# A change to a kernel

A Trainium2 kernel in raw Bass. Each change is traced through the code before it is run; then its result is given, and at the end why.

## The inputs

From the reference program:

~~~python
D_MODEL = 1024
BATCH = 1
SEQ = 512
DEPTH = 2
HEAD_DIM = 64
EPS = 1e-6
NEG = -1e30
A_HEADS = 8
A_PATTERNS = ((128, 1), (512, 4), (2048, 16))
A_BLOCK = 128
B_HEADS = 4
B_VDIM = 2 * HEAD_DIM
Q_BLOCK = 128
ATT_IN = 3 * A_HEADS * HEAD_DIM + 2 * (2 * B_HEADS * HEAD_DIM) + B_HEADS * B_VDIM
ATT_OUT = A_HEADS * HEAD_DIM + B_HEADS * B_VDIM
C_CHUNK = 128
C_GROUPS = 8
C_WIDTH = 2 * D_MODEL
C_GROUP_DIM = C_WIDTH // C_GROUPS
PEER_HEADS = 8
PEER_NKEYS = 128
PEER_EXPERTS = PEER_NKEYS * PEER_NKEYS
PEER_TOPK = 16
PEER_DKEY = 256
PEER_TOKEN_BLOCK = 128
kernel_name = 'hybrid_dilated_diff_sgu_peer'
_drawn_inputs = setup_inputs
def setup_inputs(seed: int = 0) -> dict:
    key = jax.random.key(seed)
    keys = list(jax.random.split(key, 32))
    ne = (DEPTH + 1) // 2
    no = DEPTH // 2
    def nrm(shape, scale):
        return jax.random.normal(keys.pop(), shape, jnp.float32) * scale
    def gain(shape):
        return 1.0 + nrm(shape, 0.02)
    return {
        'x': nrm((BATCH, SEQ, D_MODEL), 1.0),
        'attn_norm_g': gain((ne, D_MODEL)),
        'attn_w_in': nrm((ne, D_MODEL, ATT_IN), D_MODEL ** -0.5),
        'a_q_gain': gain((ne, HEAD_DIM)),
        'a_k_gain': gain((ne, HEAD_DIM)),
        'b_q_gain': gain((ne, 2, HEAD_DIM)),
        'b_k_gain': gain((ne, 2, HEAD_DIM)),
        'lam_q1': nrm((ne, HEAD_DIM), 0.1),
        'lam_k1': nrm((ne, HEAD_DIM), 0.1),
        'lam_q2': nrm((ne, HEAD_DIM), 0.1),
        'lam_k2': nrm((ne, HEAD_DIM), 0.1),
        'b_sub_gain': gain((ne, B_VDIM)),
        'attn_w_out': nrm((ne, ATT_OUT, D_MODEL), ATT_OUT ** -0.5),
        'sgu_norm_g': gain((no, D_MODEL)),
        'sgu_w_in': nrm((no, D_MODEL, 2 * C_WIDTH), D_MODEL ** -0.5),
        'sgu_v_gain': gain((no, C_WIDTH)),
        'sgu_w_spatial': nrm((no, C_GROUPS, C_CHUNK, C_CHUNK), 0.5 * C_CHUNK ** -0.5),
        'sgu_b_spatial': 1.0 + nrm((no, C_GROUPS, C_CHUNK), 0.1),
        'sgu_w_out': nrm((no, C_WIDTH, D_MODEL), C_WIDTH ** -0.5),
        'ffn_norm_g': gain((DEPTH, D_MODEL)),
        'peer_w_query': nrm((DEPTH, D_MODEL, PEER_HEADS * PEER_DKEY), D_MODEL ** -0.5),
        'peer_sub_keys': nrm((DEPTH, PEER_HEADS, 2, PEER_NKEYS, PEER_DKEY // 2), (PEER_DKEY // 2) ** -0.5),
        'peer_down': nrm((DEPTH, PEER_EXPERTS, D_MODEL), D_MODEL ** -0.5),
        'peer_up': nrm((DEPTH, PEER_EXPERTS, D_MODEL), PEER_HEADS ** -0.5),
    }
def setup_inputs(seed=0):
    import zlib
    import numpy as np
    out = dict(_drawn_inputs(seed))
    spreads = {}
    factors = {'a_q_gain': 4.673, 'a_k_gain': 4.399, 'sgu_norm_g': 3.098, 'sgu_v_gain': 6.929}
    for name, (base, spread) in spreads.items():
        noise = np.random.default_rng([zlib.crc32(name.encode()), seed]).standard_normal(out[name].shape)
        drawn = base * np.exp(spread * noise) if base else spread * noise
        out[name] = __import__('jax').numpy.asarray(drawn.astype(out[name].dtype))
    for name, factor in factors.items():
        out[name] = (out[name] * factor).astype(out[name].dtype)
    return out
~~~

## The kernel

This version passes the check below. Parts that the changes do not touch are left out, as marked.

~~~python
from contextlib import ExitStack
import concourse.bass as bass
from concourse import mybir
F32 = mybir.dt.float32
F32R = mybir.dt.float32r
U32 = mybir.dt.uint32
BF16 = mybir.dt.bfloat16
ALU = mybir.AluOpType
ACT = mybir.ActivationFunctionType
AX = mybir.AxisListType
P = 128
T = 512
TT = T // P
D = 1024
DC = D // P
# ... lines 16 to 25 left out
PH = 8
KEYS = 128
# ... lines 28 to 31 left out
GROUP = 8
GROUPS = KEYS // GROUP
GBLOCK = 32
# ... lines 35 to 38 left out
PQ, PDOWN, PUP = 2 * PH, KEYS, KEYS
SGU_V, SGU_U, SGU_OUT = 16, 16, 16
N_ATT = 0
N_PEER = [ATT_QK + ATT_V + ATT_OUT, 0]
N_SGU = N_PEER[0] + PQ + PDOWN + PUP
N_PEER[1] = N_SGU + SGU_V + SGU_U + SGU_OUT
N_TILES = N_PEER[1] + PQ + PDOWN + PUP
# ... lines 46 to 57 stand in the diff
        if 2 <= v < PUP and v % 2 == 1:
            return True
    return False
LO_ON_DVE = [on_dve(n) for n in range(N_TILES)]
LO_COUNT = [sum(1 for m in range(n + 1) if LO_ON_DVE[m] == LO_ON_DVE[n]) for n in range(N_TILES)]
def build(nc, weight_tiles, down0, down1, up0, up1, x_t, gains, key_t, masks, consts, lam_in, ws_t, b_sp, out_t):
    hid_dram = nc.dram_tensor("hid_scratch", [GROUPS, P, GROUP * TD], F32, kind="Internal").ap()
    gate_dram = nc.dram_tensor("gate_scratch", [GROUPS, P, GATE_BLOCKS, GROUP * GBLOCK], F32, kind="Internal").ap()
    down_rows, up_rows = [down0, down1], [up0, up1]
    with ExitStack() as ctx:
        def sb(name, shape, dt=F32):
            return ctx.enter_context(nc.sbuf_tensor(name, shape, dt))
        def sem(name):
            return ctx.enter_context(nc.semaphore(name))
        xt = sb("residual", [P, DC, T])
# ... lines 73 to 76 left out
        oph = sb("operand_hi", [P, 2, DC, T], F32R)
        opl = sb("operand_lo", [P, 2, DC, T], F32R)
        arena = sb("arena", [P, 16384])
        side = sb("side", [P, 2048])
        pair = sb("pair", [P, 2, T])
# ... lines 82 to 85 left out
        ident, ones, block_ones, iota = cst[:, 0, :], cst[:, 1, :], cst[:, 2, :], cst[:, 3, :]
        ps = ctx.enter_context(nc.psum_tensor("banks", [P, 8, 512], F32))
# ... lines 88 to 91 left out
        hi_split, lo_pool, lo_dve, tiles_done = sem("hi_split"), sem("lo_pool"), sem("lo_dve"), sem("tiles_done")
        down_gathered = [sem(f"down_gathered{b}") for b in range(DOWN_RING)]
        up_gathered = [sem(f"up_gathered{b}") for b in range(UP_RING)]
        consts_loaded, masks_loaded = sem("consts_loaded"), sem("masks_loaded")
        x_loaded = [sem(f"x_loaded{b}") for b in range(2)]
        out_stored = sem("out_stored")
# ... lines 98 to 100 left out
        (n_squared, n_summed, n_totalled, n_mean, n_root, n_inverse, n_scaled, n_hi, n_lo_even, n_lo_odd, n_spread) = (
            sem("norm_" + k) for k in NORM)
        def norm_sems(turn):
# ... lines 104 to 106 left out
            s.scaled, s.hi, s.lo_even, s.lo_odd, s.spread = n_scaled, n_hi, n_lo_even, n_lo_odd, n_spread
            s.was = {k: turn * total for k, total in NORM.items()}
            return s
        an, sn = norm_sems(0), norm_sems(2)
        pn = [norm_sems(1), norm_sems(3)]
# ... lines 112 to 120 stand in the diff
            s.keys_loaded, s.q_copied, s.scored, s.score_copied = (sem(tag + k) for k in ("_keys_loaded", "_q_copied", "_scored", "_score_copied"))
            s.dve, s.top_shifted, s.top_exp, s.routed = (sem(tag + k) for k in ("_dve", "_top_shifted", "_top_exp", "_routed"))
            s.turned, s.turn_copied, s.equals, s.g_scaled, s.experts = (
                sem(tag + k) for k in ("_turned", "_turn_copied", "_equals", "_g_scaled", "_experts"))
            s.gelu_done, s.onehots, s.gate_made, s.gate_copied = (sem(tag + k) for k in ("_gelu_done", "_onehots", "_gate_made", "_gate_copied"))
# ... lines 126 to 131 stand in the diff
            s.gated, s.gated_hi, s.gated_lo, s.added = (sem(tag + k) for k in ("_gated", "_gated_hi", "_gated_lo", "_added"))
            return s
        peer = peer_sems("peer")
        WAS = [{k: layer * total for k, total in PEER.items()} for layer in range(2)]
        (a_squared, a_summed, a_mean, a_root, a_inv, a_qk, v_copied, a_small, a_lam, a_mm) = (
            sem("att_" + k) for k in ("squared", "summed", "mean", "root", "inverse", "qk", "v_copied", "small", "lam", "lam_mm"))
        qk_raw, qk_spread = sem("att_qk_raw"), sem("att_qk_spread")
        (s_made, s_masked, s_exp, s_den, s_weights, s_turned, s_turn_copied, s_pv, s_pv_used) = (
            sem("core_" + k) for k in ("scores", "masked", "exp", "den", "weights", "turned", "turn_copied", "pv", "pv_used"))
        (b_sq, b_sum, b_mean, b_root, b_inv, out_made, b_spread, m_scaled, m_hi, m_lo, att_added) = (
            sem("mix_" + k) for k in ("sq", "sum", "mean", "root", "inv", "out_made", "spread", "scaled", "hi", "lo", "added"))
        (g_ws_loaded, g_ws, g_v, g_vsq, g_vs, g_vroot, g_vscaled, g_u, g_gate, g_tmp, g_y, y_hi, y_lo, g_added) = (
            sem("sgu_" + k) for k in ("ws_loaded", "ws", "v", "vsq", "vs", "vroot", "vscaled", "u", "gate", "tmp", "y", "hi", "lo", "added"))
# ... lines 145 to 177 left out
        def columns_step(pe, n, out, x_hi, x_lo, start=True, stop=True, ready=None):
            b = n % WRING
            wait_lo(pe, n)
            for c in range(DC):
                if ready is not None:
                    ready(c)
                w_hi, w_lo = wh[:, b, c * P:(c + 1) * P], wl[:, b, c * P:(c + 1) * P]
                pe.matmul(out, w_hi, x_hi[:, c, :], start=start and c == 0, stop=False)
                pe.matmul(out, w_hi, x_lo[:, c, :], start=False, stop=False)
                last = pe.matmul(out, w_lo, x_hi[:, c, :], start=False, stop=stop and c == DC - 1)
            last.then_inc(tiles_done, 1)
# ... lines 189 to 260 left out
        turned = arena[:, 15360:16384].rearrange("p (b t) -> p b t", b=2)
# ... lines 262 to 310 left out
        def attention_act(act):
# ... lines 312 to 342 left out
            def exp(u):
# ... lines 344 to 348 left out
                act.activation(exps(u)[:, 0:w], masked[:, u % 2, 0:w], ACT.Exp, bias=nmax[:, u % 2:u % 2 + 1], scale=-1.0,
                               accum_out=den[:, u % 4:u % 4 + 1]).then_inc(s_exp, 1)
# ... lines 351 to 434 left out
        def attention_pe(pe):
# ... lines 436 to 524 left out
            def turn(j):
# ... lines 526 to 598 left out
        def attention_dve(dve):
# ... lines 600 to 628 left out
            def mask_unit(u):
# ... lines 630 to 634 left out
                dve.tensor_tensor_reduce(out=masked[:, u % 2, 0:w], in0=ps[:, u % 2, 0:w],
                                         in1=mask[:, 0 if kind == "A" else 1, T - w:T],
                                         scale=-1.0, scalar=3.0e38, op0=ALU.add, op1=ALU.min,
                                         accum_out=nmax[:, u % 2:u % 2 + 1]).then_inc(s_masked, 1)
# ... lines 639 to 679 left out
            for p in range(LAST):
# ... lines 681 to 702 left out
                for h in range(HEADS_B):
                    if p == taken_at(4 + h) + 2:
                        dve.wait_ge(b_sum, h + 1)
                        dve.tensor_scalar(b_roots_of(h), ps[:, 7, 0:TT], 1.0 / P, EPS, ALU.mult, ALU.add).then_inc(b_mean, 1)
# ... lines 707 to 709 left out
                    if p == taken_at(4 + h) + 4:
                        dve.wait_ge(b_spread, h + 1)
                        dve.scalar_tensor_tensor(out=mixed(4 + h), in0=mixed(4 + h), scalar=sub_gain, in1=ps[:, 7, :],
# ... lines 713 to 719 stand in the diff
        keys = arena[:, 3072:5120].rearrange("p (s k) -> p s k", s=2 * PH)
        score = arena[:, 8192:16384].rearrange("p (t s k) -> p t s k", t=TT, s=2 * PH)
        e1 = arena[:, 8192:8704].rearrange("p (t k) -> p t k", t=TT)
        e2 = arena[:, 8704:9216].rearrange("p (t k) -> p t k", t=TT)
        top = arena[:, 9216:9728].rearrange("p (t h k) -> p t h k", t=TT, h=PH)
        g_all = arena[:, 9728:10240].rearrange("p (t h k) -> p t h k", t=TT, h=PH)
        gstage = arena[:, 8192:16384].rearrange("p (b j t) -> p b j t", b=2, j=KEYS)
# ... lines 727 to 737 left out
        deep_f, index_f = side[:, 256:384], side[:, 384:512]
        gsum = side[:, 1408:1440].rearrange("p (t h) -> p t h", t=TT)
        experts_f = side[:, 1440:1568]
        experts_t = side[:, 1440:1568].bitcast(U32)
        experts = side[:, 1568:1696].bitcast(U32)
# ... lines 743 to 748 stand in the diff
        oh1 = oph_flat[:, 4096:6144].rearrange("p (b t i) -> p b t i", b=2, i=KEYS)
        eq2 = oph_flat[:, 6144:8192].rearrange("p (b t i) -> p b t i", b=2, i=KEYS)
        picked = arena[:, 6144:7168].bitcast(BF16).rearrange("p (h k a) -> p h k a", h=PH, k=TOPK)
        oh2 = arena[:, 6144:8192].rearrange("p (b t i) -> p b t i", b=2, i=KEYS)
# ... lines 753 to 759 stand in the diff
        def gate_ps(u):
# ... lines 761 to 790 stand in the diff
            k -= UNIT_DOTS
# ... lines 792 to 803 stand in the diff
            for m in range(PQ):
                load_tile(sp, n0 + m)
                if m == 3:
                    sp.wait_ge(ready, value)
                    sp.dma_start(keys, key_t[layer]).then_inc(s.keys_loaded, 16)
            def store_hid(q):
                sp.wait_ge(s.gelu_done, was["gelu_done"] + 4 * q + 4)
                sp.dma_start(hid_dram[q // 2, :, q % 2 * 4 * TD:(q % 2 + 1) * 4 * TD],
                             hbuf[:, q % 2 * 4:q % 2 * 4 + 4, :]).then_inc(s.hid_stored[q % 2], 16)
# ... lines 813 to 819 stand in the diff
                    for half in range(2):
                        sp.wait_ge(s.hid_stored[half], was["hid_stored"] + 16 * (GROUP_ORDER[g] + 1))
# ... lines 822 to 830 stand in the diff
            for h in range(PDOWN):
                load_tile(sp, n0 + PQ + h)
                if h >= 11 and h % 4 == 3 and (h - 11) // 4 < 2 * (GROUPS - 1):
                    store_hid((h - 11) // 4)
                if h in gate_slots:
# ... lines 836 to 846 stand in the diff
                load_tile(sp, u0 + k)
                load_gate(1, k)
            for v in range(PUP):
# ... lines 850 to 858 left out
        def peer_act(act, layer):
            s, was, n0 = peer, WAS[layer], N_PEER[layer]
# ... lines 861 to 866 left out
            for m in range(PQ):
# ... lines 868 to 871 left out
                act.copy(pair[:, m % 2, :], ps[:, m % 4, :]).then_inc(s.q_copied, 1)
            def gated_hi(g, j):
                if j == 0 and g >= 1:
                    act.wait_ge(tiles_done, n0 + PQ + PDOWN + 8 * (g - 1))
                act.wait_ge(s.gated, was["gated"] + 8 * g + j + 1)
                act.copy(up_hi[g % 2][:, j, :], hid_in[1 - g % 2][:, j, :]).then_inc(s.gated_hi, 1)
            def scale(u):
                act.wait_ge(s.equals, was["equals"] + u + 1)
                for t in range(8):
                    last = act.mul(oh2[:, u % 2, t, :], eq2[:, u % 2, t, :].bitcast(F32), columns_t[:, 2, 8 * u + t:8 * u + t + 1])
                last.then_inc(s.g_scaled, 1)
            def evacuate(u):
                for q in (2 * u, 2 * u + 1):
# ... lines 885 to 895 stand in the diff
                if h == UNIT_FROM:
                    act.wait_ge(s.turn_copied, was["turn_copied"] + 1)
                for u in units_at(h):
                    scale(u)
                    if u:
                        evacuate(u - 1)
                if h == UNIT_TILE[-1] + 1:
                    evacuate(UNITS - 1)
                act.wait_ge(tiles_done, n0 + PQ + h + 1)
                if h >= 8 and h % 4 == 0:
                    act.wait_ge(s.hid_stored[h // 4 % 2], was["hid_stored"] + 16 * (h // 8))
                act.activation(hbuf[:, h % 8, :], ps[:, DENSE[h % 3], 0:TD], ACT.Gelu_apprx_tanh).then_inc(s.gelu_done, 1)
                if h >= PDOWN - 4:
                    for j in range(2 * (h - PDOWN + 4), 2 * (h - PDOWN + 4) + 2):
                        gated_hi(0, j)
            def place_w(c):
                if c < 2:
                    act.wait_ge(s.w_copied, was["w_copied"] + 1)
# ... lines 914 to 920 stand in the diff
                    act.wait_ge(s.dotted, was["dotted"] + P)
# ... lines 922 to 943 stand in the diff
            s, was, n0 = peer, WAS[layer], N_PEER[layer]
            norm_pool(pool, pn[layer])
            for m in range(PQ):
                ahead_lo(pool, n0 + m)
            def gather_down(k):
                if k == 0:
                    pool.wait_ge(s.experts, was["experts"] + 1)
                if k >= DOWN_RING:
                    pool.wait_ge(s.dotted, was["dotted"] + k - DOWN_RING + 1)
                pool.indirect_dma_start(ring[k % DOWN_RING], None, down_rows[layer],
                                        bass.IndirectOffsetOnAxis(ap=experts[:, k:k + 1], axis=0)).then_inc(down_gathered[k % DOWN_RING], 16)
            def gather_up(j):
# ... lines 956 to 975 stand in the diff
                if layer == 0 and c >= 1:
                    norm_sum(pool, sn, c)
        def peer_pe(pe, layer):
            s, was, n0 = peer, WAS[layer], N_PEER[layer]
            norm_total(pe, pn[layer])
# ... lines 981 to 1005 left out
            pe.wait_ge(s.q_copied, was["q_copied"] + PQ)
            def gates_of(u):
                pe.wait_ge(s.onehots, was["onehots"] + u + 1)
                pe.wait_ge(s.g_scaled, was["g_scaled"] + u + 1)
                for q in (2 * u, 2 * u + 1):
                    if q >= 2:
                        pe.wait_ge(s.gate_copied, was["gate_copied"] + q - 1)
                    out = gate_ps(q)
                    for t in range(4):
                        b, tk = u % 2, q % 2 * 4 + t
                        last = pe.matmul(out[:, t, :], oh1[:, b, tk, :].bitcast(F32), oh2[:, b, tk, :], start=t == 0, stop=True,
                                         skip_group_check=True)
                    last.then_inc(s.gate_made, 1)
            for h in range(PDOWN):
                if h == 2:
# ... lines 1021 to 1035 stand in the diff
            def rows_up(q):
                c, i = q // 4, q % 4
                pe.wait_ge(s.z_ready, was["z_ready"] + c + 1)
# ... lines 1039 to 1053 stand in the diff
                    pe.wait_ge(s.added, was["added"] + v - 3)
                g = v // 8
                columns_step(pe, u0 + v, ps[:, v % 4, 0:TD], up_hi[g % 2], up_lo[g % 2],
# ... lines 1057 to 1069 stand in the diff
            s, was, n0 = peer, WAS[layer], N_PEER[layer]
            norm_dve(dve, pn[layer], G_FFN + layer * DC)
            for hp in range(2 * PH):
                dve.wait_ge(s.scored, was["scored"] + hp + 1)
                dve.tensor_copy(score[:, :, hp, :], ps[:, (4, 7)[hp % 2], :].rearrange("p (t k) -> p t k", t=TT)).then_inc(s.score_copied, 1)
            dve.wait_ge(s.score_copied, was["score_copied"] + 2 * PH)
            def link(ins):
                links[0] += 1
                ins.then_inc(s.dve, 1)
                dve.wait_ge(s.dve, links[0])
            dots = [0]
            def dot():
                k = dots[0]
                dots[0] += 1
                row = ring[k % DOWN_RING]
# ... lines 1085 to 1090 stand in the diff
                    dot()
            def route(tt, between):
                for hp in range(2 * PH):
                    last = dve.max(tv[:, hp, 0:8], score[:, tt, hp, :])
# ... lines 1095 to 1166 left out
            dve.tensor_copy(experts, experts_f).then_inc(s.experts, 1)
# ... lines 1168 to 1175 left out
            dve.tensor_tensor(g_own.rearrange("p (h k) -> p h k", h=PH), g_all[:, 0],
                              gsum[:, 0, :, None].to_broadcast([P, PH, TOPK]), ALU.mult).then_inc(s.routed, 1)
            for tt in range(1, TT):
                last = dve.tensor_tensor(g_all[:, tt], g_all[:, tt], gsum[:, tt, :, None].to_broadcast([P, PH, TOPK]), ALU.mult)
# ... lines 1180 to 1187 stand in the diff
                if u >= 2:
                    dve.wait_ge(s.gate_made, was["gate_made"] + 2 * u - 2)
                dve.tensor_tensor(eq2[:, u % 2], iota8, of_tokens(1, 8 * u), ALU.is_equal).then_inc(s.equals, 1)
                dve.tensor_tensor(oh1[:, u % 2], iota8, of_tokens(0, 8 * u), ALU.is_equal).then_inc(s.onehots, 1)
                dot_until(ROUTE_DOTS + UNIT_DOTS * (u + 1) // UNITS)
# ... lines 1193 to 1198 stand in the diff
                if g == 1:
                    dve.wait_ge(s.gelu_done, was["gelu_done"] + PDOWN - GROUP + j + 1)
                dve.tensor_tensor(hid_in[b][:, j, :].rearrange("p (n t) -> p n t", n=GATE_BLOCKS),
                                  hid_in[b][:, j, :].rearrange("p (n t) -> p n t", n=GATE_BLOCKS), gate_in[:, b, :, j, :],
                                  ALU.mult).then_inc(s.gated, 1)
            def gated_lo(g, j):
                dve.wait_ge(s.gated_hi, was["gated_hi"] + 8 * g + j + 1)
                dve.tensor_tensor(up_lo[g % 2][:, j, :], hid_in[1 - g % 2][:, j, :], up_hi[g % 2][:, j, :].bitcast(F32),
# ... lines 1207 to 1212 stand in the diff
            for v in range(PUP):
# ... lines 1214 to 1231 stand in the diff
        su = arena[:, 8192:16384].rearrange("p (c t) -> p c t", c=CH)
        ws = side[:, 0:1024].rearrange("p (g t) -> p g t", g=GRP)
        bsp = side[:, 1024:2048].rearrange("p (g t) -> p g t", g=GRP)
        GATE_LAG = 8
        def y_buf(c):
            return 1 - c // DC
        vss = small[:, 32:48].rearrange("p (t b) -> p t b", t=TT)
        vrs = small[:, 48:52]
        def sgu_sp(sp):
# ... lines 1241 to 1247 stand in the diff
                load_tile(sp, N_SGU + k)
        def sgu_act(act):
            act.wait_ge(peer.added, PUP)
            norm_square(act, sn, DC - 1)
            norm_hi(act, sn)
            for s in range(SGU_V):
                ahead_hi(act, N_SGU + s)
                if s % 4 == 3:
                    b = s // 4
                    act.wait_ge(tiles_done, N_SGU + s + 1)
                    for tt in range(TT):
                        act.activation(sv[:, tt, b * 512:(b + 1) * 512], ps[:, b % 2 * 4 + tt, :], ACT.Gelu_apprx_tanh).then_inc(g_v, 1)
# ... lines 1260 to 1308 left out
        def sgu_pe(pe):
# ... lines 1310 to 1337 left out
            for s in range(SGU_OUT):
                half, o = s // 4 % 2, s // 8 * 4 + s % 4
# ... lines 1340 to 1350 left out
        def sgu_dve(dve):
            norm_dve(dve, sn, G_SGU)
            for b in range(4):
                for tt in range(TT):
# ... lines 1355 to 1358 left out
                    dve.tensor_tensor_reduce(out=pair[:, 0, :], in0=v, in1=v, scale=1.0, scalar=0.0, op0=ALU.mult, op1=ALU.add,
                                             accum_out=vss[:, tt, b:b + 1]).then_inc(g_vsq, 1)
# ... lines 1361 to 1369 left out
            for c in range(CH):
# ... lines 1371 to 1379 left out
                dve.tensor_tensor(pair[:, c % 2, :], pair[:, c % 2, :], su[:, c, :], ALU.mult).then_inc(g_y, 1)
            for o in range(DC):
                dve.wait_ge(tiles_done, N_SGU + SGU_V + SGU_U + o // 4 * 8 + 4 + o % 4 + 1)
                dve.tensor_tensor(xt[:, o, :], xt[:, o, :], ps[:, o % 7, :], ALU.add).then_inc(g_added, 1)
        @block.sync
        def _(sp):
            sp.dma_start(xt[:, 0:4, :], x_t[:, 0:4, :]).then_inc(x_loaded[0], 16)
            sp.dma_start(cst[:, :, :], consts).then_inc(consts_loaded, 16)
            sp.dma_start(xt[:, 4:8, :], x_t[:, 4:8, :]).then_inc(x_loaded[1], 16)
# ... lines 1389 to 1391 left out
            peer_sp(sp, 0)
            sgu_sp(sp)
            peer_sp(sp, 1)
# ... lines 1395 to 1401 stand in the diff
        def _(act):
            attention_act(act)
            peer_act(act, 0)
# ... lines 1405 to 1424 left out
def kernel(**inputs):
# ... lines 1426 to 1465 left out
    consts = np.stack([eye, np.ones((128, 128)), np.kron(np.eye(2), np.ones((64, 64))), np.tile(np.arange(128), (128, 1))],
                      axis=1).astype(np.float32)
# ... lines 1468 to 1491 left out
~~~

## The check

Each version is built for the chip and then run in the instruction-level simulator with its race detector on. The run must end, and the outputs must be finite and agree with the reference within bounds. A version can fail by a data race, a semaphore race, a deadlock, NaN or inf, wrong values, a read of memory that it has not written, or a refusal by the build. The simulator fills memory that was never written with NaN and refuses most reads of bytes that still belong to an earlier tile. The race detector takes semaphore waits and drains, with what follows from them, as order. Queue order serves between TensorE's matmuls and transposes, except in the row-tile case below; on another engine it does not order a compute instruction's write after an earlier compute instruction's read, whatever the distance. It also counts as data races, when nothing orders them, two engines on one PSUM bank and 32-partition quadrant, reads included; two matmuls from different row tiles of one tiling mode into one bank and quadrant; and two Pool instructions in which different Q7 cores both read or both write the same 16 partitions, the cores being counted from each operand's start partition. A wait on an engine's compute instruction covers its earlier compute instructions. Most reads of SBUF or PSUM bytes last written under another tensor's name are refused, padding included.

## Change 1, to the kernel above

~~~diff
--- before.py
+++ after.py
@@ -46,12 +46,16 @@
 G_ATT, G_FFN, G_SGU, G_V, G_QK, G_SUB = 0, 8, 24, 32, 48, 64
 N_GAIN = 65
 G = P
-TD = T - G
+X = 32
+D0 = G + X
+TD = T - D0
 UNITS = TD // 8
 GATE_BLOCKS = TD // GBLOCK
 DOWN_RING, UP_RING = 6, 7
 GROUP_ORDER = [0, GROUPS - 1] + list(range(1, GROUPS - 1))
 PARTS = 4
+PART_BLOCKS = [0, 3, 6, 9, GATE_BLOCKS]
+GATE_STORED = [16 * (GATE_BLOCKS // 2), 16 * (GATE_BLOCKS - GATE_BLOCKS // 2)]
 def on_dve(n):
     for n0 in N_PEER:
         v = n - (n0 + PQ + PDOWN)
@@ -112,9 +116,10 @@
         PEER = {"keys_loaded": 16, "q_copied": PQ, "scored": PQ, "score_copied": PQ, "top_shifted": 1, "top_exp": 1, "routed": 2,
                 "turned": 1, "turn_copied": 1, "equals": UNITS, "g_scaled": UNITS, "experts": 1, "gelu_done": PDOWN, "onehots": UNITS,
                 "gate_made": 2 * UNITS, "gate_copied": 2 * UNITS, "dotted": P, "hid_g": 1, "w_made": 1, "w_turned": 1, "w_copied": 1,
-                "z_cleared": 1, "z_ready": G // 16, "quads": G // 4, "acc_copied": 1, "acc_turned": 2, "rows_added": 2,
+                "z_cleared": 1, "z_ready": D0 // 16, "quads": D0 // 4, "acc_copied": 2, "acc_turned": 4, "rows_added": 4,
+                "x_indexed": 1, "x_copied": 2, "x_rows": 1, "x_dotted": X, "hid_x": 1, "w_x": 1,
                 "gated": PUP, "gated_hi": PUP, "gated_lo": PUP, "added": PUP,
-                "hid_stored": 16 * (GROUPS - 1), "gate_stored": 16 * GATE_BLOCKS // 2}
+                "hid_stored": 16 * (GROUPS - 1)}
         links = [0]
         def peer_sems(tag):
             s = Sems()
@@ -126,6 +131,9 @@
             s.dotted, s.hid_g, s.w_made, s.w_turned, s.w_copied, s.z_cleared, s.z_ready = (
                 sem(tag + k) for k in ("_dotted", "_hid_g", "_w_made", "_w_turned", "_w_copied", "_z_cleared", "_z_ready"))
             s.quads, s.acc_copied, s.acc_turned, s.rows_added = (sem(tag + k) for k in ("_quads", "_acc_copied", "_acc_turned", "_rows_added"))
+            s.x_indexed, s.x_copied, s.x_rows, s.x_dotted, s.hid_x, s.w_x = (
+                sem(tag + k) for k in ("_x_indexed", "_x_copied", "_x_rows", "_x_dotted", "_hid_x", "_w_x"))
+            s.x_gathered = sem(tag + "_x_gathered")
             s.hid_stored = [sem(f"{tag}_hid_stored{b}") for b in range(2)]
             s.gate_stored = [sem(f"{tag}_gate_stored{b}") for b in range(2)]
             s.group_loaded = [sem(f"{tag}_group_loaded{b}") for b in range(2)]
@@ -713,7 +721,7 @@
                                                  op0=ALU.mult, op1=ALU.mult).then_inc(m_scaled, 1)
             for k in range(DC):
                 add_group(DC + k, k % 4)
-        hbuf = arena[:, 0:3072].rearrange("p (s t) -> p s t", s=8)
+        hbuf = arena[:, 0:GROUP * TD].rearrange("p (s t) -> p s t", s=GROUP)
         cand = arena[:, 6144:6144 + PH * CAND].rearrange("p (h c) -> p h c", h=PH)
         cand_wide = cand[:, :, 0:WIDE * TOPK].rearrange("p h (a b) -> p h a b", a=WIDE)
         cand_deep = cand[:, :, WIDE * TOPK:CAND].rearrange("p h (a b) -> p h a b", a=TOPK - WIDE)
@@ -743,6 +751,10 @@
         w_t = side[:, 1568:1696]
         hid_g = side[:, 1696:1824]
         g_own = side[:, 1824:1952]
+        x_up_f, x_up = side[:, 1088:1120], side[:, 1120:1152].bitcast(U32)
+        x_down_f, x_down = side[:, 1152:1184], side[:, 1184:1216].bitcast(U32)
+        x_gate_t, x_gate = side[:, 1216:1248], side[:, 1248:1280]
+        hid_x, w_x, w_xt = side[:, 1280:1312], side[:, 1312:1344], side[:, 1344:1376]
         columns_t = side[:, 0:3 * TD].rearrange("p (q t) -> p q t", q=3)
         zeroed = side[:, 0:1088].rearrange("p (b z) -> p b z", b=2)
         oph_flat, opl_flat = (a.rearrange("p b c t -> p (b c t)") for a in (oph, opl))
@@ -753,7 +765,10 @@
         up_hi = [oph_flat[:, o:o + DC * TD].rearrange("p (c t) -> p c t", t=TD) for o in (4096, 0)]
         up_lo = [opl_flat[:, o:o + DC * TD].rearrange("p (c t) -> p c t", t=TD) for o in (4096, 0)]
         ring = [pair[:, :, :].rearrange("p b t -> p (b t)"), rows[:, 0, :], rows[:, 1, :]]
-        ring += [arena[:, 3072:4096], arena[:, 4096:5120], arena[:, 5120:6144], arena[:, 15360:16384]]
+        ring += [arena[:, 2816:3840], arena[:, 3840:4864], arena[:, 4864:5888], arena[:, 15360:16384]]
+        x_row = arena[:, 14336:15360].rearrange("p (d t) -> p d t", d=2)
+        x_copies = [opl_flat[:, o:o + DC * P].rearrange("p (c t) -> p c t", c=DC) for o in (6144, 7168)]
+        x_second = ps[:, 4:8:3, :]
         x_rows = ps[:, 5:7, :].rearrange("p b t -> p (b t)")
         acc = ps[:, 5:7, :]
         iota8 = ps[:, 4, 0:KEYS][:, None, :].to_broadcast([P, 8, KEYS])
@@ -761,30 +776,35 @@
             return ps[:, 2 + u % 2, :].rearrange("p (t j) -> p t j", j=KEYS)
         def of_tokens(q, t0):
             return columns_t[:, q, t0:t0 + 8][:, :, None].to_broadcast([P, 8, KEYS])
-        hid_in = [arena[:, o:o + GROUP * TD].rearrange("p (j t) -> p j t", j=GROUP) for o in (0, 6144)]
-        gate_in = arena[:, 9216:15360].rearrange("p (b n j t) -> p b n j t", b=2, n=GATE_BLOCKS, j=GROUP)
+        hid_in = [arena[:, o:o + GROUP * TD].rearrange("p (j t) -> p j t", j=GROUP) for o in (0, 5888)]
+        gate_in = arena[:, 8704:8704 + 2 * GROUP * TD].rearrange("p (b n j t) -> p b n j t", b=2, n=GATE_BLOCKS, j=GROUP)
         def loaded_by(layer, g):
             whole, first = 32 * PARTS, 16 * PARTS
             if g % 2 == 0:
                 return (layer * GROUPS // 2 + g // 2 + 1) * whole
             return (layer * GROUPS // 2 + g // 2 + 1) * whole - (layer + 1) * (whole - first)
         UNIT_FROM = 73
-        UNIT_TILE = [UNIT_FROM + u * 5 // 6 for u in range(UNITS)]
+        UNIT_TILE = [UNIT_FROM + u * 7 // 8 for u in range(UNITS)]
         TURN_TILE = UNIT_FROM - 3
-        ROUTE_DOTS, UNIT_DOTS, TAIL_DOTS = 60, 60, 8
-        QUADS = G // 4
+        ROUTE_DOTS, UNIT_DOTS, TAIL_DOTS = 54, 64, 10
+        QUADS, QUADS_X = G // 4, X // 4
         DENSE = (0, 1, 7)
-        QUAD_TILE = [13 + q * 32 // 10 for q in range(QUADS)]
+        QUAD_TILE = [13 + q * 12 // 5 for q in range(QUADS)] + [93 + q * 13 // 5 for q in range(QUADS_X)]
+        X_TILE = [PDOWN + k * 11 // 4 for k in range(X)]
+        X_FIRST = PDOWN - 6
+        GATHER_X_AT = [PDOWN - 3] + [X_TILE[k] + 1 for k in range(X - 1)]
         W_TILE = 3
         def units_at(h):
             return [u for u in range(UNITS) if UNIT_TILE[u] == h]
         def quads_at(v):
-            return [q for q in range(QUADS) if QUAD_TILE[q] == v]
+            return [q for q in range(QUADS + QUADS_X) if QUAD_TILE[q] == v]
         def row_token(j):
+            if j >= G:
+                return X // 4 * (j % 4) + (j - G) // 4
             return G // 4 * (j % 4) + j // 4
         def dot_tile(k):
             if k < ROUTE_DOTS:
-                return 19 + k * 51 // ROUTE_DOTS
+                return 15 + k * (TURN_TILE - 16) // ROUTE_DOTS
             k -= ROUTE_DOTS
             if k < UNIT_DOTS:
                 return UNIT_TILE[k * UNITS // UNIT_DOTS]
@@ -792,12 +812,12 @@
             return UNIT_TILE[-1] + 1 + k
         def after_dot(k):
             return dot_tile(k) + (3 if k < ROUTE_DOTS else 1)
-        GATHER_DOWN_AT = [17 + k // 2 if k < DOWN_RING else after_dot(k - DOWN_RING) for k in range(P)]
+        GATHER_DOWN_AT = [13 + k // 2 if k < DOWN_RING else after_dot(k - DOWN_RING) for k in range(P)]
         UP_ORDER = [6] + [(P - DOWN_RING + i) % DOWN_RING for i in range(DOWN_RING)]
         GATHER_UP_AT = [PDOWN - 4] + [dot_tile(P - DOWN_RING + i) + 1 for i in range(DOWN_RING)]
-        GATHER_UP_AT += [PDOWN + QUAD_TILE[(j - UP_RING) // 4] + 1 + (j - UP_RING) % 4 // 2 for j in range(UP_RING, P)]
+        GATHER_UP_AT += [PDOWN + QUAD_TILE[(j - UP_RING) // 4] + 1 + (j - UP_RING) % 4 // 2 for j in range(UP_RING, D0)]
         DOWN_COUNT = [-(-(P - b) // DOWN_RING) for b in range(DOWN_RING)]
-        UP_COUNT = [-(-(P - b) // UP_RING) for b in range(UP_RING)]
+        UP_COUNT = [-(-(D0 - b) // UP_RING) for b in range(UP_RING)]
         def peer_sp(sp, layer):
             s, was, n0 = peer, WAS[layer], N_PEER[layer]
             ready, value = (att_added, 2 * DC) if layer == 0 else (g_added, DC)
@@ -813,7 +833,7 @@
             def store_gates(n):
                 sp.wait_ge(s.gate_copied, was["gate_copied"] + 8 * n + 8)
                 dst = gate_dram[:, :, n, :].rearrange("g p r -> p g r")
-                sp.dma_start(dst, gstage[:, n % 2, :, :].rearrange("p (g j) t -> p g (j t)", g=GROUPS)).then_inc(s.gate_stored[n % 2], 16)
+                sp.dma_start(dst, gstage[:, 1 - n % 2, :, :].rearrange("p (g j) t -> p g (j t)", g=GROUPS)).then_inc(s.gate_stored[1 - n % 2], 16)
             def load_hid(g, part):
                 b, w = 1 - g % 2, GROUP // PARTS
                 if part == 0:
@@ -822,9 +842,9 @@
                 sp.dma_start(hid_in[b][:, w * part:w * part + w, :].rearrange("p j t -> p (j t)"),
                              hid_dram[GROUP_ORDER[g], :, w * TD * part:w * TD * (part + 1)]).then_inc(s.group_loaded[b], 16)
             def load_gate(g, part):
-                b, w = 1 - g % 2, GATE_BLOCKS // PARTS
-                sp.dma_start(gate_in[:, b, w * part:w * part + w, :, :].rearrange("p n j t -> p (n j t)"),
-                             gate_dram[GROUP_ORDER[g], :, w * part:w * part + w, :].rearrange("p n r -> p (n r)")).then_inc(s.group_loaded[b], 16)
+                b, n0, n1 = 1 - g % 2, PART_BLOCKS[part], PART_BLOCKS[part + 1]
+                sp.dma_start(gate_in[:, b, n0:n1, :, :].rearrange("p n j t -> p (n j t)"),
+                             gate_dram[GROUP_ORDER[g], :, n0:n1, :].rearrange("p n r -> p (n r)")).then_inc(s.group_loaded[b], 16)
             HID_AT = [UNIT_TILE[-1] + d for d in (8, 9, 10, 11)]
             GATE_AT = [UNIT_TILE[-1] + d for d in (10, 11, 12, 13)]
             gate_slots = {UNIT_TILE[4 * n + 3] + 7: n for n in range(GATE_BLOCKS)}
@@ -836,11 +856,11 @@
                     store_gates(gate_slots[h])
                 if h in HID_AT:
                     if h == HID_AT[0]:
-                        sp.wait_ge(s.gate_stored[0], was["gate_stored"] + 16 * (GATE_BLOCKS // 2))
+                        sp.wait_ge(s.gate_stored[0], (layer + 1) * GATE_STORED[0])
                     load_hid(0, HID_AT.index(h))
                 if h in GATE_AT:
                     if h == GATE_AT[0]:
-                        sp.wait_ge(s.gate_stored[1], was["gate_stored"] + 16 * (GATE_BLOCKS // 2))
+                        sp.wait_ge(s.gate_stored[1], (layer + 1) * GATE_STORED[1])
                     load_gate(0, GATE_AT.index(h))
             u0 = n0 + PQ + PDOWN
             for k in range(RING):
@@ -885,11 +905,17 @@
                     n = q // 8
                     act.wait_ge(s.gate_made, was["gate_made"] + q + 1)
                     if q % 8 == 0 and n >= 2:
-                        act.wait_ge(s.gate_stored[n % 2], was["gate_stored"] + 16 * (n // 2))
+                        act.wait_ge(s.gate_stored[1 - n % 2], layer * GATE_STORED[1 - n % 2] + 16 * (n // 2))
                     t0 = q % 8 * 4
-                    act.copy(gstage[:, n % 2, :, t0:t0 + 4], gate_ps(q).rearrange("p t j -> p j t")).then_inc(s.gate_copied, 1)
+                    act.copy(gstage[:, 1 - n % 2, :, t0:t0 + 4], gate_ps(q).rearrange("p t j -> p j t")).then_inc(s.gate_copied, 1)
             for h in range(PDOWN):
                 ahead_hi(act, n0 + PQ + h)
+                if h == 6:
+                    act.wait_ge(pn[layer].lo_even, pn[layer].was["lo_even"] + DC // 2)
+                    act.wait_ge(pn[layer].lo_odd, pn[layer].was["lo_odd"] + DC // 2)
+                    for part, operand in enumerate((oph, opl)):
+                        tokens = operand[:, 0, :, G:D0].bitcast(F32)[:, :, None, :].to_broadcast([P, DC, G // X, X])
+                        act.copy(x_copies[part].rearrange("p c (r t) -> p c r t", r=G // X), tokens).then_inc(s.x_copied, 1)
                 if h == TURN_TILE - 1:
                     act.wait_ge(s.top_shifted, was["top_shifted"] + 1)
                     act.activation(g_all, g_all, ACT.Exp).then_inc(s.top_exp, 1)
@@ -914,7 +940,12 @@
                 else:
                     act.wait_ge(s.quads, was["quads"] + 4 * (c - 1))
                 dst = zeroed[:, c % 2, 31:543].rearrange("p (g i r) -> p g i r", g=4, i=4)[:, :, :, 0]
-                act.copy(dst, w_t.rearrange("p (g m) -> p g m", g=4)[:, :, 4 * c:4 * c + 4]).then_inc(s.z_ready, 1)
+                if c < QUADS // 4:
+                    act.copy(dst, w_t.rearrange("p (g m) -> p g m", g=4)[:, :, 4 * c:4 * c + 4]).then_inc(s.z_ready, 1)
+                else:
+                    act.wait_ge(s.w_x, was["w_x"] + 1)
+                    m0 = 4 * c - QUADS
+                    act.copy(dst, w_xt.rearrange("p (g m) -> p g m", g=4)[:, :, m0:m0 + 4]).then_inc(s.z_ready, 1)
             for v in range(PUP):
                 ahead_hi(act, n0 + PQ + PDOWN + v)
                 if v == W_TILE:
@@ -922,22 +953,29 @@
                     act.activation(hid_g, hid_g, ACT.Gelu_apprx_tanh).then_inc(s.hid_g, 1)
                 if v == W_TILE + 4:
                     act.wait_ge(s.w_turned, was["w_turned"] + 1)
-                    act.copy(w_t, ps[:, 4, 0:P]).then_inc(s.w_copied, 1)
+                    act.copy(w_t, ps[:, 5, 0:P]).then_inc(s.w_copied, 1)
                     act.wait_ge(s.z_cleared, was["z_cleared"] + 1)
                     place_w(0)
                     place_w(1)
-                for c in range(2, QUADS // 4):
+                if v == X_TILE[-1] - PDOWN + 2:
+                    act.wait_ge(s.x_dotted, was["x_dotted"] + X)
+                    act.activation(hid_x, hid_x, ACT.Gelu_apprx_tanh).then_inc(s.hid_x, 1)
+                for c in range(2, (QUADS + QUADS_X) // 4):
                     if v == QUAD_TILE[4 * c] - 2:
                         place_w(c)
+                if v == QUAD_TILE[QUADS - 1] + 2:
+                    act.wait_ge(s.quads, was["quads"] + QUADS)
+                    act.copy(x_row, acc).then_inc(s.acc_copied, 1)
                 if v == QUAD_TILE[-1] + 2:
-                    act.wait_ge(s.quads, was["quads"] + QUADS)
-                    act.copy(pair[:, :, :], acc).then_inc(s.acc_copied, 1)
+                    act.wait_ge(s.quads, was["quads"] + QUADS + QUADS_X)
+                    act.wait_ge(s.acc_turned, was["acc_turned"] + 2)
+                    act.copy(x_row, acc).then_inc(s.acc_copied, 1)
                 if v // 8 + 1 < GROUPS:
                     gated_hi(v // 8 + 1, v % 8)
                 elif layer == 0 and v % 8:
                     c = v % 8 - 1
                     if c % 4 == 0:
-                        act.wait_ge(s.rows_added, c // 4 + 1)
+                        act.wait_ge(s.rows_added, c // 4 + 3)
                     act.wait_ge(s.added, PUP - DC + c + 1)
                     norm_square(act, sn, c)
         def peer_pool(pool, layer):
@@ -956,20 +994,32 @@
                 if j == 0:
                     pool.wait_ge(s.turn_copied, was["turn_copied"] + 1)
                     for half in range(2):
-                        pool.wait_ge(s.gate_stored[half], was["gate_stored"] + 16 * (GATE_BLOCKS // 2))
+                        pool.wait_ge(s.gate_stored[half], (layer + 1) * GATE_STORED[half])
                 if 1 <= j < UP_RING:
                     pool.wait_ge(s.dotted, was["dotted"] + P - DOWN_RING + j)
                 if j >= UP_RING:
                     pool.wait_ge(s.quads, was["quads"] + (j - UP_RING) // 4 + 1)
-                t = row_token(j)
+                t, index = row_token(j), experts_t if j < G else x_up
                 pool.indirect_dma_start(ring[UP_ORDER[j % UP_RING]], None, up_rows[layer],
-                                        bass.IndirectOffsetOnAxis(ap=experts_t[:, t:t + 1], axis=0)).then_inc(up_gathered[j % UP_RING], 16)
+                                        bass.IndirectOffsetOnAxis(ap=index[:, t:t + 1], axis=0)).then_inc(up_gathered[j % UP_RING], 16)
+            def gather_second(k):
+                if k == 0:
+                    pool.wait_ge(s.x_indexed, was["x_indexed"] + 1)
+                    for half in range(2):
+                        pool.wait_ge(s.gate_stored[half], (layer + 1) * GATE_STORED[half])
+                else:
+                    pool.wait_ge(s.x_dotted, was["x_dotted"] + k)
+                pool.indirect_dma_start(x_row.rearrange("p d t -> p (d t)"), None, down_rows[layer],
+                                        bass.IndirectOffsetOnAxis(ap=x_down[:, k:k + 1], axis=0)).then_inc(s.x_gathered, 16)
             for h in range(PDOWN + PUP):
                 ahead_lo(pool, n0 + PQ + h)
+                for k in range(X):
+                    if GATHER_X_AT[k] == h:
+                        gather_second(k)
                 for k in range(P):
                     if GATHER_DOWN_AT[k] == h:
                         gather_down(k)
-                for j in range(P):
+                for j in range(D0):
                     if GATHER_UP_AT[j] == h:
                         gather_up(j)
                 c = h - PDOWN - PUP + DC - 1
@@ -1021,15 +1071,23 @@
                     pe.wait_ge(s.score_copied, was["score_copied"] + 2 * PH)
                 if h >= 3:
                     pe.wait_ge(s.gelu_done, was["gelu_done"] + h - 2)
-                columns_step(pe, n0 + PQ + h, ps[:, DENSE[h % 3], 0:TD], oph[:, 0, :, G:T], opl[:, 0, :, G:T])
+                columns_step(pe, n0 + PQ + h, ps[:, DENSE[h % 3], 0:TD], oph[:, 0, :, D0:T], opl[:, 0, :, D0:T])
                 if h == TURN_TILE:
                     pe.wait_ge(s.routed, was["routed"] + 2)
                     for q, src in enumerate((e1, e2, g_all.rearrange("p t h k -> p t (h k)"))):
                         for tt in range(1, TT):
                             pe.transpose(ps[:, 2 + q, (tt - 1) * P:tt * P], src[:, tt, :], ident)
-                    pe.transpose(ps[:, 4, TD:T], experts_f, ident).then_inc(s.turned, 1)
+                    pe.transpose(ps[:, 4, T - P:T], experts_f, ident).then_inc(s.turned, 1)
                 for u in units_at(h):
                     gates_of(u)
+                if h == X_FIRST:
+                    pe.wait_ge(s.onehots, was["onehots"] + UNITS)
+                    pe.wait_ge(s.x_copied, was["x_copied"] + 2)
+                    for c in range(DC):
+                        out = ps[:, (4, 7)[c // 4], c % 4 * P:(c % 4 + 1) * P]
+                        pe.matmul(out, x_copies[0][:, c, :].bitcast(F32), ident, start=True, stop=False)
+                        last = pe.matmul(out, x_copies[1][:, c, :].bitcast(F32), ident, start=False, stop=True)
+                    last.then_inc(s.x_rows, 1)
             u0 = n0 + PQ + PDOWN
             pe.wait_ge(s.gelu_done, was["gelu_done"] + PDOWN)
             pe.wait_ge(s.gate_copied, was["gate_copied"] + 2 * UNITS)
@@ -1039,15 +1097,19 @@
                 for j in range(4 * q, 4 * q + 4):
                     pe.wait_ge(up_gathered[j % UP_RING], 16 * (layer * UP_COUNT[j % UP_RING] + j // UP_RING + 1))
                 if q == 0:
+                    pe.wait_ge(s.w_copied, was["w_copied"] + 1)
+                if q == QUADS:
+                    pe.wait_ge(s.acc_copied, was["acc_copied"] + 1)
+                if q in (0, QUADS):
                     for d in range(2):
-                        pe.matmul(acc[:, d, :], zeroed[:, 1, 0:1].to_broadcast([P, P]), ring[6][:, d * 512:(d + 1) * 512],
+                        pe.matmul(acc[:, d, :], zeroed[:, 1, 0:1].to_broadcast([P, P]), ring[UP_ORDER[4 * q % UP_RING]][:, d * 512:(d + 1) * 512],
                                   start=True, stop=False, skip_group_check=True)
                 for d in range(2):
                     for g in range(4):
-                        z0 = 32 * (4 * g + i) + 31 - q
+                        z0 = 32 * (4 * g + i) + 31 - q % QUADS
                         last = pe.matmul(acc[32 * g:32 * g + 32, d, :], zeroed[:, c % 2, z0:z0 + 32],
                                          ring[UP_ORDER[(4 * q + g) % UP_RING]][:, d * 512:(d + 1) * 512],
-                                         start=False, stop=q == QUADS - 1, skip_group_check=True)
+                                         start=False, stop=q in (QUADS - 1, QUADS + QUADS_X - 1), skip_group_check=True)
                 last.then_inc(s.quads, 1)
             for v in range(PUP):
                 if v >= 4:
@@ -1057,13 +1119,18 @@
                              ready=(lambda c, g=g: pe.wait_ge(s.gated_lo, was["gated_lo"] + 8 * g + c + 1)) if v % 8 == 0 else None)
                 if v == W_TILE + 3:
                     pe.wait_ge(s.w_made, was["w_made"] + 1)
-                    pe.transpose(ps[:, 4, 0:P], hid_g, ident).then_inc(s.w_turned, 1)
+                    pe.transpose(ps[:, 5, 0:P], hid_g, ident).then_inc(s.w_turned, 1)
                 for q in quads_at(v):
                     rows_up(q)
-                if v == QUAD_TILE[-1] + 3:
-                    pe.wait_ge(s.acc_copied, was["acc_copied"] + 1)
+                if v in (QUAD_TILE[QUADS - 1] + 3, QUAD_TILE[-1] + 3):
+                    second = v == QUAD_TILE[-1] + 3
+                    pe.wait_ge(s.acc_copied, was["acc_copied"] + 1 + second)
+                    if second:
+                        pe.wait_ge(s.rows_added, was["rows_added"] + 2)
+                    else:
+                        pe.wait_ge(s.x_dotted, was["x_dotted"] + X)
                     for c in range(DC):
-                        turn = pe.transpose(ps[:, (7, 4)[c // 4], c % 4 * P:(c % 4 + 1) * P], pair[:, c // 4, c % 4 * P:(c % 4 + 1) * P], ident)
+                        turn = pe.transpose(ps[:, (7, 4)[c // 4], c % 4 * P:(c % 4 + 1) * P], x_row[:, c // 4, c % 4 * P:(c % 4 + 1) * P], ident)
                         if c % 4 == 3:
                             turn.then_inc(s.acc_turned, 1)
         def peer_dve(dve, layer):
@@ -1085,6 +1152,12 @@
                 dve.wait_ge(down_gathered[k % DOWN_RING], 16 * (layer * DOWN_COUNT[k % DOWN_RING] + k // DOWN_RING + 1))
                 dve.tensor_tensor_reduce(out=row, in0=row, in1=x_rows, scale=1.0, scalar=0.0, op0=ALU.mult, op1=ALU.add,
                                          accum_out=hid_g[:, k:k + 1]).then_inc(s.dotted, 1)
+            def dot_second(k):
+                if k == 0:
+                    dve.wait_ge(s.x_rows, was["x_rows"] + 1)
+                dve.wait_ge(s.x_gathered, 16 * (layer * X + k + 1))
+                dve.tensor_tensor_reduce(out=x_row, in0=x_row, in1=x_second, scale=1.0, scalar=0.0, op0=ALU.mult, op1=ALU.add,
+                                         accum_out=hid_x[:, k:k + 1]).then_inc(s.x_dotted, 1)
             i16 = ranks[:, None, None, :].to_broadcast([P, PH, TOPK, TOPK])
             def dot_until(n):
                 while dots[0] < n:
@@ -1180,8 +1253,11 @@
             last.then_inc(s.routed, 1)
             dve.wait_ge(s.turned, was["turned"] + 1)
             for q in range(3):
-                dve.tensor_copy(columns_t[:, q, :], ps[:, 2 + q, 0:TD])
-            dve.tensor_copy(experts_t, ps[:, 4, TD:T]).then_inc(s.turn_copied, 1)
+                dve.tensor_copy(columns_t[:, q, :], ps[:, 2 + q, X:X + TD])
+            dve.tensor_copy(x_gate_t, ps[:, 4, 0:X])
+            link(dve.tensor_copy(x_down_f, ps[:, 3, 0:X]))
+            link(dve.scalar_tensor_tensor(out=x_up_f, in0=ps[:, 2, 0:X], scalar=float(KEYS), in1=x_down_f, op0=ALU.mult, op1=ALU.add))
+            dve.tensor_copy(experts_t, ps[:, 4, T - P:T]).then_inc(s.turn_copied, 1)
             dve.wait_ge(s.turn_copied, was["turn_copied"] + 1)
             link(dve.tensor_copy(ps[:, 4, 0:KEYS], iota))
             for u in range(UNITS):
@@ -1193,6 +1269,10 @@
             dot_until(P)
             dve.wait_ge(s.g_scaled, was["g_scaled"] + UNITS)
             dve.memset(side[:, 0:1088], 0.0).then_inc(s.z_cleared, 1)
+            dve.transpose(x_gate, x_gate_t)
+            link(dve.transpose(x_down_f, x_up_f))
+            dve.tensor_copy(x_up, x_up_f)
+            dve.tensor_copy(x_down, x_down_f).then_inc(s.x_indexed, 1)
             def gate_slice(g, j):
                 b = 1 - g % 2
                 dve.wait_ge(s.group_loaded[b], loaded_by(layer, g))
@@ -1207,6 +1287,7 @@
                                   ALU.subtract).then_inc(s.gated_lo, 1)
             for j in range(GROUP):
                 gate_slice(0, j)
+            dve.wait_ge(s.x_rows, was["x_rows"] + 1)
             for j in range(GROUP):
                 gated_lo(0, j)
             u0 = n0 + PQ + PDOWN
@@ -1214,18 +1295,31 @@
                 g, k = v // 8, v % 8
                 if v + AHEAD < PUP and LO_ON_DVE[u0 + v + AHEAD]:
                     split_lo(dve, u0 + v + AHEAD, lo_dve)
+                for x in range(X):
+                    if X_TILE[x] == PDOWN + v:
+                        dot_second(x)
+                if v == X_TILE[-1] - PDOWN + 4:
+                    dve.wait_ge(s.hid_x, was["hid_x"] + 1)
+                    link(dve.tensor_tensor(w_x, hid_x, x_gate, ALU.mult))
+                    dve.transpose(w_xt, w_x).then_inc(s.w_x, 1)
                 if v == W_TILE + 1:
                     dve.wait_ge(s.hid_g, was["hid_g"] + 1)
                     dve.tensor_tensor(hid_g, hid_g, g_own, ALU.mult).then_inc(s.w_made, 1)
-                if v == QUAD_TILE[-1] + 5:
+                if v == QUAD_TILE[QUADS - 1] + 5:
                     for half in range(2):
                         dve.wait_ge(s.acc_turned, was["acc_turned"] + half + 1)
                         dve.tensor_tensor(xt[:, 4 * half:4 * half + 4, 0:G], xt[:, 4 * half:4 * half + 4, 0:G],
                                           ps[:, (7, 4)[half], :].rearrange("p (c t) -> p c t", c=4), ALU.add).then_inc(s.rows_added, 1)
+                if v == QUAD_TILE[-1] + 5:
+                    for half in range(2):
+                        dve.wait_ge(s.acc_turned, was["acc_turned"] + 2 + half + 1)
+                        columns = xt[:, 4 * half:4 * half + 4, G:D0].rearrange("p c (g m) -> p c g m", g=4)
+                        sums = ps[:, (7, 4)[half], :].rearrange("p (c g m) -> p c g m", c=4, g=4)[:, :, :, 0:X // 4]
+                        dve.tensor_tensor(columns, columns, sums, ALU.add).then_inc(s.rows_added, 1)
                 if g + 1 < GROUPS:
                     gate_slice(g + 1, k)
                 dve.wait_ge(tiles_done, u0 + v + 1)
-                dve.tensor_tensor(xt[:, k, G:T], xt[:, k, G:T], ps[:, v % 4, 0:TD], ALU.add).then_inc(s.added, 1)
+                dve.tensor_tensor(xt[:, k, D0:T], xt[:, k, D0:T], ps[:, v % 4, 0:TD], ALU.add).then_inc(s.added, 1)
                 if g + 1 < GROUPS:
                     gated_lo(g + 1, k)
         sv = arena[:, 0:8192].rearrange("p (t v) -> p t v", t=TT)
@@ -1241,7 +1335,7 @@
             for k in range(RING):
                 load_tile(sp, N_SGU + k)
             sp.wait_ge(peer.added, PUP)
-            sp.wait_ge(peer.rows_added, 2)
+            sp.wait_ge(peer.rows_added, 4)
             sp.dma_start(ws.rearrange("p g t -> p (g t)"), ws_t).then_inc(g_ws_loaded, 16)
             sp.dma_start(bsp.rearrange("p g t -> p (g t)"), b_sp.to_broadcast([P, GRP * P])).then_inc(g_ws_loaded, 16)
             for k in range(RING, SGU_V + SGU_U + SGU_OUT):
@@ -1395,7 +1489,7 @@
             for c in range(DC):
                 sp.wait_ge(peer.added, WAS[1]["added"] + PUP - DC + c + 1)
                 if c % 4 == 0:
-                    sp.wait_ge(peer.rows_added, WAS[1]["rows_added"] + c // 4 + 1)
+                    sp.wait_ge(peer.rows_added, WAS[1]["rows_added"] + c // 4 + 3)
                 sp.dma_start(out_t[:, c, :], xt[:, c, :]).then_inc(out_stored, 16)
             sp.wait_ge(out_stored, 16 * DC)
         @block.scalar
~~~

### Trace

1. The hunks in order.
- Constants: X=32, D0=160, TD=352, UNITS=44, GATE_BLOCKS=11, new PART_BLOCKS and GATE_STORED.
- PEER totals and semaphores: x_* names added, acc_* counts doubled, gate_stored dropped.
- Views: hbuf becomes 0:2816. Down ring slots move to 2816, 3840 and 4864. x_row is arena 14336:15360, x_copies is opl_flat 6144:8192, x_second is PSUM banks 4 and 7. hid_in and gate_in move.
- Schedules: UNIT_TILE, QUAD_TILE, X_TILE, X_FIRST and the gather tables.
- SP: gate staging buffers swap parity. Gate loads are cut by PART_BLOCKS.
- ACT: token copies at h=6, hid_x gelu, more place_w calls, two acc copies into x_row.
- Pool: gather_second. PE: x_rows matmuls at X_FIRST, extra quads, second turn. DVE: index and gate transposes, dot_second, w_x, second row addition.
- SGU and the output store: higher rows_added waits.

2. Gate staging. The store of block n uses `gstage[:, 1 - n % 2]` and `gate_stored[1 - n % 2]`. Even n (0 to 10) makes six stores, 96, on index 1. Odd n makes five, 80, on index 0. `GATE_STORED` is [16*5, 16*6] = [80, 96], which agrees. ACT at n=2 waits for index 1 at 16, the store of n=0. At n=10 it waits for 80, the stores of n=0 to 8. In layer 1 the base is `layer * GATE_STORED[...]`. The counts hold.

3. Can hid_in[1] (5888:8704) be loaded over oh2 (6144:8192) while PE still reads it? UNIT_TILE[43] = 73+37 = 110, so `gate_slots` puts n=10 at h=117, and `store_gates(10)` waits for gate_copied at 88. HID_AT starts at 118 on the same SP queue. All 88 evacuations, hence all gate matmuls, precede the load. gate_in ends at 8704+5632 = 14336, exactly where x_row begins, and its load waits for both gate_stored totals. No overlap is left.

4. Ring slot 2816:3840 and the keys at 3072:5120: `gather_down(0)` waits for `s.experts`, which follows all scoring. Gathers into slot 15360 (up) and x_row both wait for both gate_stored totals. These are ordered.

5. x_copies. ACT at h=6 waits for lo_even and lo_odd, then writes opl_flat 6144:8192 through broadcast reads of half 0. Each view is 8*128 = 1024 columns, four repeats of 32 tokens, legal for ACT in SBUF. up_lo[0] covers 4096:6912 and would overwrite x_copies[0]; `dve.wait_ge(s.x_rows, was["x_rows"] + 1)` stands before the first `gated_lo(0, j)`. That closes it. Where `rows` lives is in left-out lines.

6. x_rows arithmetic. With x_copies as the stationary operand and ident moving, out[m, n] = x[n, m], so partition m holds token m % 32 and column n holds the feature of chunk c. The hi and lo parts form one start/stop pair. Each start clears bits across the bank, not data, and earlier pairs are already complete. In itself the result is right.

7. The banks those matmuls write. `out = ps[:, (4, 7)[c // 4], ...]` targets bank 4 for c=0..3 and bank 7 for c=4..7. Bank 4 held the iota copy; its last readers are the equality tests, and `pe.wait_ge(s.onehots, was["onehots"] + UNITS)` covers them. Bank 7 is also named in `DENSE = (0, 1, 7)`, which still rotates. Who uses bank 7 around X_FIRST?

8. X_FIRST = 128-6 = 122. The PE loop runs `columns_step(..., ps[:, DENSE[h % 3], 0:TD], ...)` first. Bank 7 belongs to h % 3 = 2: h=119, 122, 125. Since 122 = 3*40+2, this very tile puts its dense output in bank 7, columns 0:352. The `if h == X_FIRST` block follows directly. Its two waits are onehots at 44 (DVE) and x_copied at 2 (ACT at h=6). Neither depends on the gelu of h=122. The wait at the top of h=122 is gelu_done >= 120, so it covers tiles 0 to 119 only.

9. The other side: ACT at h=122 waits for tiles_done of that tile, posted by its last matmul, then runs `act.activation(hbuf[:, h % 8, :], ps[:, DENSE[h % 3], 0:TD], ...)`. From that moment ACT reads bank 7 on all quadrants while PE, after only the bank 4 pairs, writes bank 7 columns 0:512. Could some other wait order them? The unit loop's gate_copied waits end at h=110; gates_of(43) needs gate_copied up to 86, unrelated to tile 122. x_rows is posted after the writes and ACT does not wait on it before that gelu. The route back from ACT to PE through gelu_done is gelu_done >= 123, which PE first awaits at h=125, after the writes. So nothing orders the read and the writes. The Trainium skill's PSUM page says that a TensorE write and a ScalarE read of one bank and quadrant at once raise a collision, and they touch the same bytes here as well.

10. A second consequence: h=125 runs columns_step into bank 7 again, with a start that overwrites columns 0:352 of x_second. `dot_second(0)` comes at X_TILE[0] = 128, v=0, and waits for x_rows alone. It would therefore take dense scores in place of features 512 to 863, giving wrong dots. h=127 uses bank 1, so nothing restores bank 7. Between x_rows and the dots on DVE, the h=125 gelu read of bank 7 is a further neighbour, though the dense tiles are later waited on through gated work.

11. Does anything stop the run sooner? DVE posts z_cleared, then x_indexed, then slices group 0 before its x_rows wait; the PE block needs onehots, posted earlier. Pool's gather at h=125 waits for x_indexed and gate_stored. X_TILE[31] = 213, that is v=85, and hid_x follows at v=87. QUAD_TILE[31] = 87 and the extra quads run from 93 to 111. place_w(8) at v=91 needs w_x, posted at v=89. No cycle appears.

12. Later buffers. ACT's first acc copy into x_row at v=89 follows its own x_dotted wait at v=87. The second copy waits for acc_turned at 2. PE's first turn into banks 7 and 4 waits for x_dotted; the second waits for rows_added at 2. Quad 32 waits for acc_copied before restarting banks 5 and 6. Side columns 1088:1376 lie between zeroed and gsum. DVE transposes work in 32-by-32 blocks, matching the 4 by 32 slot layout. These hold on the printed lines.

13. Weighing. The bank 7 conflict at h=122 of layer 0 needs no unlucky left-out line: both accesses and all their waits are printed. It is met before the wrong dots of step 10, which would otherwise show as wrong values. The race detector should report a PE write against an ACT read in PSUM bank 7.

Verdict before the run: it fails with a data race (chance of passing: 4 in 100).

### Result

The version failed with a data race.

~~~text
PsumBankConflict: PSUM bank conflict (core 0): Activation READ(banks) and the earlier PE WRITE(banks) both use PSUM bank 7, partitions 0-31, and nothing orders them: the earlier instruction is PE instruction #5027 and engine Activation is only synchronized with PE instructions through #5011.
Prior Instruction I-16471 :  PE Matmult out=[dt.float32@banks_set+3968:[[4096, 128], [1, 128]]] in=[dt.float32@constants_set:[[512, 128], [1, 128]], dt.float32@operand_lo_set+8064:[[8192, 128], [1, 128]]] start_tensor_calc=False stop_tensor_calc=True tile_size=(128, 128) tile_position=(0, 0)  update:S[peer_x_rows]++1
Current Instruction I-3774 : ACT Activation wait:S[tiles_done]>=171 out=[dt.float32@arena_set+704:[[16384, 128], [1, 352]]] in=[dt.float32@banks_set+3584:[[4096, 128], [1, 352]], 0, 1, 0] func=ActivationFunctionType.Gelu_apprx_tanh  update:S[peer_gelu_done]++1
~~~

## Trying a fix

Steps 8 and 9 found it: ACT's I-3774, waiting for `tiles_done` at 171, is the gelu of h=122; PE #5027, which posts `x_rows`, writes bank 7 while ACT knows PE only through #5011. The repair must also remove step 10's overwrite at h=125.

~~~diff
--- before.py
+++ after.py
@@ -792,5 +792,5 @@
         QUAD_TILE = [13 + q * 12 // 5 for q in range(QUADS)] + [93 + q * 13 // 5 for q in range(QUADS_X)]
         X_TILE = [PDOWN + k * 11 // 4 for k in range(X)]
-        X_FIRST = PDOWN - 6
+        X_FIRST = PDOWN - 2
         GATHER_X_AT = [PDOWN - 3] + [X_TILE[k] + 1 for k in range(X - 1)]
         W_TILE = 3
@@ -1082,4 +1082,5 @@
                     gates_of(u)
                 if h == X_FIRST:
+                    pe.wait_ge(s.gelu_done, was["gelu_done"] + X_FIRST)
                     pe.wait_ge(s.onehots, was["onehots"] + UNITS)
                     pe.wait_ge(s.x_copied, was["x_copied"] + 2)
~~~

At h=126 the last dense use of bank 7, h=125, is past, and `gelu_done` at 126 says that its gelu has read it; tiles 126 and 127 use banks 0 and 1. The gelu of 125 needs only earlier PE tiles and `s.gated`, which DVE posts before its `x_rows` wait, so no cycle shows. The main risk is a fault in left-out lines or in the later x_row stages that this one hid. Chance of passing: 77 in 100.

The patched version passed the check.

The run confirms that, with this patch, the check reports no race and the values agree; it was not run on a chip, and the new `X_FIRST` and the added wait were not run apart. The patch cures the fault. It gives up the earlier start of the 16 matmuls, and PE now awaits the gelu of h=125 at h=126. Another place, not run, is after the loop, below `pe.wait_ge(s.gelu_done, was["gelu_done"] + PDOWN)`. The forecast's "needs only earlier PE tiles and `s.gated`" is false: at h=124 ACT also waits for `hid_stored[1]`, and the body of `ahead_hi` is left out.

## Why change 1 failed

The deciding rule is the checker's: two engines on one PSUM bank and quadrant need an order between them, reads included. The Trainium skill's PSUM page has the same rule. A run on a chip could go wrong too: that page gives `PSUM_COLLISION` and wrong reads for overlapping accesses, and the matmuls can overwrite columns that the gelu still needs.

Before the change, the dense rotation alone wrote bank 7 in these tiles, and PE's wait for `h - 2` gelus covered the bank's previous reader, tile h-3.

The trace in hindsight. Steps 8 and 9 decided it. The message confirms the pair, the bank and the layer.

One phrase in step 10 is false: `dot_second(0)` "waits for x_rows alone". It also has `dve.wait_ge(s.x_gathered, 16 * (layer * X + k + 1))`. Its conclusion stands from the code. That second fault was not run to; the patched version removes it as well, since its x_rows matmuls come after the last dense tile in bank 7.

Step 13 says too much with "all their waits are printed": the bodies of `wait_lo` and `ahead_hi`, which PE and ACT call before these accesses, are in left-out lines, though the message shows that they give no order here. Step 5 left the place of `rows` to unseen lines, without effect. The pass bears on steps 11 and 12 through the patched version, which keeps the later stages; the failing version did not get that far.

To carry over. When a new PSUM result is placed in a bank that a rotating output also uses, find the rotation's bank at the chosen trip and at every later trip until the result's last read. Check that waits, direct or through other engines, order the write after the completion of any earlier read by another engine of the same bank and quadrant.
